# A change to a kernel

A Trainium2 kernel in Tile for eight cores. Each change is traced through the code before it is run; then its result is given, and at the end why.

## The inputs

From the reference program:

~~~python
D_MODEL = 2048
BATCH = 1
SEQ = 128
DEPTH = 1
DEC_BATCH = 1
DEC_SEQ = 512
PAST_LEN = 128
GRID_W = 64
N_HEADS = 8
QK_NOPE_DIM = 128
ROPE_DIM = 64
V_DIM = 128
KV_RANK = 256
ATTN_W = N_HEADS * V_DIM
CONV_W = D_MODEL - ATTN_W
CONV_K = 3
Q_COLS = N_HEADS * (QK_NOPE_DIM + ROPE_DIM)
IN_COLS = Q_COLS + KV_RANK + ROPE_DIM + 3 * CONV_W
D_FF = -(-8 * D_MODEL // (3 * 256)) * 256
Q_BLOCK = 128
ROPE_THETA = 10000.0
EPS = 1e-6
kernel_name = "hybrid_mla_shortconv_diffusion_step"
_drawn_inputs = setup_float32
def setup_float32(seed: int = 0) -> dict:
    key = jax.random.key(0)
    ks = jax.random.split(key, 24)
    f32 = jnp.float32
    def nrm(k, shape, s=1.0):
        return jax.random.normal(k, shape, f32) * s
    def gain(k, shape):
        return 1.0 + 0.05 * jax.random.normal(k, shape, f32)
    return {
        'x_prompt': nrm(ks[0], (BATCH, SEQ, D_MODEL)),
        'x_sample': nrm(ks[1], (DEC_BATCH, DEC_SEQ, D_MODEL)),
        'cache_ckv': nrm(ks[2], (DEC_BATCH, DEPTH, PAST_LEN, KV_RANK)),
        'cache_krope': nrm(ks[3], (DEC_BATCH, DEPTH, PAST_LEN, ROPE_DIM)),
        'c': nrm(ks[4], (DEC_BATCH, D_MODEL)),
        'c_ctx': nrm(ks[5], (D_MODEL,)),
        'w_ada': nrm(ks[6], (DEPTH, D_MODEL, 6 * D_MODEL), 0.5 * D_MODEL ** -0.5),
        'b_ada': nrm(ks[7], (DEPTH, 6 * D_MODEL), 0.02),
        'g_norm1': gain(ks[8], (DEPTH, D_MODEL)),
        'w_in': nrm(ks[9], (DEPTH, D_MODEL, IN_COLS), D_MODEL ** -0.5),
        'g_kv': gain(ks[10], (DEPTH, KV_RANK)),
        'w_uk': nrm(ks[11], (DEPTH, KV_RANK, N_HEADS, QK_NOPE_DIM), KV_RANK ** -0.5),
        'w_uv': nrm(ks[12], (DEPTH, KV_RANK, N_HEADS, V_DIM), KV_RANK ** -0.5),
        'w_conv': nrm(ks[13], (DEPTH, CONV_K, CONV_W), CONV_K ** -0.5),
        'g_attn_out': gain(ks[14], (DEPTH, ATTN_W)),
        'g_conv_out': gain(ks[15], (DEPTH, CONV_W)),
        'w_out': nrm(ks[16], (DEPTH, D_MODEL, D_MODEL), D_MODEL ** -0.5),
        'g_norm2': gain(ks[17], (DEPTH, D_MODEL)),
        'w_gate_up': nrm(ks[18], (DEPTH, D_MODEL, 2 * D_FF), D_MODEL ** -0.5),
        'w_down': nrm(ks[19], (DEPTH, D_FF, D_MODEL), D_FF ** -0.5),
        'g_final': gain(ks[20], (D_MODEL,)),
    }
def setup_float32(seed=0):
    import zlib
    import numpy as np
    out = dict(_drawn_inputs(seed))
    spreads = {}
    factors = {'cache_krope': 3.351, 'g_attn_out': 5.654, 'g_conv_out': 5.62, 'g_norm2': 4.099}
    for name, (base, spread) in spreads.items():
        noise = np.random.default_rng([zlib.crc32(name.encode()), seed]).standard_normal(out[name].shape)
        drawn = base * np.exp(spread * noise) if base else spread * noise
        out[name] = __import__('jax').numpy.asarray(drawn.astype(out[name].dtype))
    for name, factor in factors.items():
        out[name] = (out[name] * factor).astype(out[name].dtype)
    return out
def setup_inputs():
    return {k: jnp.asarray(v).astype(jnp.bfloat16) for k, v in setup_float32(0).items()}
~~~

## The kernel

This version passes the check below.

~~~python
import numpy as np
import ml_dtypes
from concourse import mybir
import concourse.bass as bass
BF = mybir.dt.bfloat16
F32 = mybir.dt.float32
AF = mybir.ActivationFunctionType
ALU = mybir.AluOpType
AX = mybir.AxisListType
EPS = 1e-6
ALL8 = ("core_a", "core_b", "hbm")
GROUPS = [list(range(8))]
SCALE = float((128 + 64) ** -0.5)
def input_shard_spec():
    return {
        "x_sample": (None, ALL8, None),
        "x_prompt": (None, ALL8, None),
        "g_norm1": (None, ALL8),
        "g_norm2": (None, ALL8),
        "g_attn_out": (None, ALL8),
        "g_conv_out": (None, ALL8),
        "w_conv": (None, None, ALL8),
        "w_uk": (None, None, ALL8, None),
        "w_uv": (None, None, ALL8, None),
        "w_out": (None, None, ALL8),
        "w_down": (None, ALL8, None),
    }
def _constants():
    bf = ml_dtypes.bfloat16
    ident = np.eye(128, dtype=np.float32)
    rot = np.zeros((128, 3, 64), np.float32)
    for d in range(32):
        rot[d + 32, 0, d] = -1.0
        rot[d, 0, d + 32] = 1.0
        rot[64 + d + 32, 1, d] = -1.0
        rot[64 + d, 1, d + 32] = 1.0
    for d in range(64):
        rot[64 + d, 2, d] = 1.0
    wide = np.zeros((128, 48), np.float32)
    for p in range(128):
        wide[p, 16 + p % 16] = 1.0
    selg = np.zeros((128, 2, 2, 128), np.float32)
    for r in range(8):
        for m in range(2):
            for g in range(2):
                selg[r * 4 + m * 2 + g, g, m, 16 * r:16 * r + 16] = 1.0
    cb = np.concatenate([ident, rot.reshape(128, 192), wide, selg.reshape(128, 512)], axis=1).astype(bf)
    rows = np.repeat(np.arange(8, dtype=np.float32), 64)
    cols = np.tile(np.arange(64, dtype=np.float32), 8)
    inv = (np.float32(10000.0) ** (-np.arange(16, dtype=np.float32) / np.float32(16))).astype(np.float32)
    ang = np.concatenate([rows[:, None] * inv, cols[:, None] * inv], axis=-1).astype(np.float32)
    cs, sn = np.cos(ang).T, np.sin(ang).T
    cf = np.zeros((128, 1024 + 128), np.float32)
    cf[0:64, 0:512] = np.concatenate([cs, cs], 0)
    cf[0:64, 512:1024] = np.concatenate([sn, sn], 0)
    p = np.arange(128)
    cf[:, 1024:] = (p[:, None] % 16 == p[None, :] % 16) / 2048.0
    return cb, cf
def kernel(tc, ins, outs):
    nc = tc.nc
    PE, ACT, DVE, PL, SP = nc.tensor, nc.scalar, nc.vector, nc.gpsimd, nc.sync
    cb_np, cf_np = _constants()
    cb_d = nc.inline_tensor(cb_np, name="cb_d")
    cf_d = nc.inline_tensor(cf_np, name="cf_d")
    def dep(inst, after):
        tc.add_manual_dep(inst.ins, after.ins.name,
                          mybir.DependencyInfo(mybir.DependencyClass.Sync, mybir.DependencyReason.DATA),
                          reason="pace")
    with tc.sbuf_pool(name="sb", bufs=1) as pool, \
         tc.psum_pool(name="psb", bufs=3) as psb, tc.psum_pool(name="pss", bufs=2) as pss, \
         tc.manual_schedule():
        top = [0]
        def at(name, shape, dt, off):
            return pool.tile(shape, dt, name=name, offset=off)
        def nbytes(shape, dt):
            n = 1
            for s in shape[1:]:
                n *= s
            n *= 4 if dt == F32 else 2
            return (n + 63) // 64 * 64
        class Region:
            def __init__(self, size):
                self.base = top[0]
                self.size = size
                top[0] += size
                self.cur = 0
            def reset(self):
                self.cur = 0
            def __call__(self, name, shape, dt):
                t = at(name, shape, dt, self.base + self.cur)
                self.cur += nbytes(shape, dt)
                assert self.cur <= self.size, (name, self.cur, self.size)
                return t
        def big():
            return psb.tile([128, 1024], F32, name="big")
        def small(shape, dt):
            return pss.tile(shape, dt, name="small")
        R1 = Region(47104)
        R1b = Region(32768)
        R2 = Region(46 * 1024)
        RM = Region(20480)
        RY = Region(20608)
        RP = Region(212800 - top[0])
        cb = RP("cb", [128, 880], BF)
        ident = cb[:, 0:128]
        rotm = cb[:, 128:320].rearrange("p (a d) -> p a d", a=3)
        wide = cb[:, 320:368]
        selg = cb[:, 368:880].rearrange("p (g m q) -> p g m q", g=2, m=2)
        ones_c = RP("ones_c", [128, 1], BF)
        ones_h = RP("ones_h", [8, 128], BF)
        ones_d = RP("ones_d", [8, 128], BF)
        mhalf = RP("mhalf", [128, 1], F32)
        eps_t = RP("eps_t", [128, 1], F32)
        vecT = RP("vecT", [128, 21], F32)
        xr = RP("xr", [128, 2, 8, 80], BF)
        sgc = RP("sgc", [128, 32], F32)
        cT = RP("cT", [128, 2, 16], BF)
        blk = RP("blk", [128, 2, 2, 2], F32)
        modg = RP("modg", [128, 8, 8], F32)
        modT = RP("modT", [128, 3, 2, 2], F32)
        g2c = RP("g2c", [128, 4], BF)
        g2row = RP("g2row", [4, 128], BF)
        g2all = RP("g2all", [32, 128], BF)
        G2 = RP("G2", [128, 2, 256], F32)
        gF = RP("gF", [128, 256], BF)
        gkv = RP("gkv", [80, 256], BF)
        st = RP("st", [128, 64], F32)
        wo = RP("wo", [128, 16, 256], BF)
        x2 = RP("x2", [128, 2, 640], F32)
        X2o = RP("X2o", [128, 5, 256], BF)
        Rn = RP("Rn", [128, 640], F32)
        rowc = RP("rowc", [1, 640], BF)
        rowa = RP("rowa", [1, 640], BF)
        rowy = RP("rowy", [1, 640], BF)
        rg_c = RP("rg_c", [8, 640], BF)
        rg_a = RP("rg_a", [8, 640], BF)
        rg_y = RP("rg_y", [8, 640], BF)
        crow = RP("crow", [32, 128], BF)
        cg = RP("cg", [128, 8, 2, 80], BF)
        yl0 = [RP("yl0A", [128, 384], BF), RP("yl0B", [128, 258], BF)]
        yl1 = RP("yl1", [128, 642], BF)
        sqt = RP("sqt", [128, 640], BF)
        bias = RP("bias", [128, 8], F32)
        ga2 = RP("ga2", [128, 2, 2], F32)
        cn_out = RP("cn_out", [128, 256], BF)
        kn_out = RP("kn_out", [128, 64], BF)
        ada1 = [R1(f"ada1_{a}", [128, 16, 256], BF) for a in range(2)]
        x_own = R1("x_own", [80, 2048], BF)
        xhat = R1("xhat", [80, 2048], BF)
        wckv = R1("wckv", [128, 16, 320], BF)
        wq = R1("wq", [128, 16, 256], BF)
        adaX = [ada1[0], ada1[1], at("ada_2", [128, 16, 256], BF, R1.base + 24576), at("ada_5", [128, 16, 256], BF, R1.base + 24576 + 10240)]
        ckT = at("ckT", [128, 2, 640], BF, R1.base + 16384 + 4096)
        hown = R1("hown", [128, 16, 80], BF)
        wcv = [R1b(f"wcv{i}", [128, 16, 128], BF) for i in range(3)]
        hg = [R1b(f"hg{i}", [128, 8, 4, 80], BF) for i in range(4)]
        TA = 384
        SEGA, SEGB = ((0, 384),), ((384, 512), (512, 640))
        mc = [RM("mcA", [128, 8, 384], BF), RM("mcB", [128, 8, 256], BF)]
        ma = [RM("maA", [128, 8, 384], BF), RM("maB", [128, 8, 256], BF)]
        yg0 = [RY("yg0A", [128, 8, 384], BF), RY("yg0B", [128, 8, 258], BF)]
        yg1 = RY("yg1", [128, 8, 642], BF)
        def tok(pair, r, lo, hi):
            return pair[0][:, r, lo:hi] if lo < TA else pair[1][:, r, lo - TA:hi - TA]
        rowsA = R2("rowsA", [14, 128], BF)
        rowsB = R2("rowsB", [7, 128], BF)
        ckc = R2("ckc", [128, 256], BF)
        krc = R2("krc", [128, 64], BF)
        wuk = R2("wuk", [128, 2, 128], BF)
        wuv = R2("wuv", [128, 2, 128], BF)
        ckcT = R2("ckcT", [128, 2, 128], BF)
        cn = R2("cn", [80, 256], BF)
        cnT = R2("cnT", [128, 2, 80], BF)
        qn = R2("qn", [128, 640], BF)
        qr = R2("qr", [64, 640], BF)
        tall = R2("tall", [128, 512], BF)
        kT = R2("kT", [128, 768], BF)
        krT = R2("krT", [64, 768], BF)
        krT_end = R2.cur
        V = R2("V", [128, 6, 128], BF)
        cos_f = R2("cos_f", [64, 1024], F32)
        cosT, sinT = cos_f[0:64, 0:512], cos_f[0:64, 512:1024]
        bsel = RP("bsel", [128, 128], F32)
        P = [R2(f"P{i}", [128, 640], BF) for i in range(5)]
        PT = R2("PT", [128, 5, 512], BF)
        PTp = R2("PTp", [128, 128], BF)
        xTo = R2("xTo", [128, 16, 80], BF)
        oa = [R2("oaA", [128, 384], BF), R2("oaB", [128, 256], BF)]
        cvr = R2("cvr", [128, 640], BF)
        cvs = [R2("cvsA", [128, 384], BF), R2("cvsB", [128, 256], BF)]
        ta = R2("ta", [64, 512], F32)
        tb = R2("tb", [64, 512], F32)
        us = R2("us", [128, 640], F32)
        zp = R2("zp", [128, 643], F32)
        yc = R2("yc", [128, 641], F32)
        pid = SP.partition_id()
        ACT.dma_start(out=x_own[0:64, :], in_=ins["x_sample"][0])
        ACT.dma_start(out=x_own[64:80, :], in_=ins["x_prompt"][0])
        ACT.dma_start(out=cb[:], in_=cb_d[:, :])
        PL.dma_start(out=crow[0:16, :], in_=ins["c_ctx"].rearrange("(k p) -> k p", p=128))
        PL.dma_start(out=crow[16:32, :], in_=ins["c"][0].rearrange("(k p) -> k p", p=128))
        ACT.preload_act_table_set("natural_log_exp_and_others")
        PL.memset(eps_t[:], EPS)
        PL.memset(mhalf[:], -0.5)
        PL.memset(ones_c[:], 1.0)
        PL.memset(ones_h[:], 1.0 / 1024)
        PL.memset(ones_d[:], 1.0 / 2048)
        PL.memset(zp[:, 0:1], 0.0)
        PL.memset(zp[:, 513:514], 0.0)
        PL.memset(zp[:, 642:643], 0.0)
        def ada_src(a, k0, k1):
            return ins["w_ada"][0, k0 * 128:k1 * 128, bass.ds(pid * 256 + a * 2048, 256)].rearrange("(k p) n -> p k n", p=128)
        GN1, BAD, GN2, GAT, GCV, WCV = 0, 2, 14, 16, 17, 18
        for a in (1, 0):
            for h in range(2):
                SP.dma_start(out=ada1[a][:, 8 * h:8 * h + 8, :], in_=ada_src(a, 8 * h, 8 * h + 8))
            if a == 1:
                SP.dma_start(out=rowsA[0:2, :], in_=ins["g_norm1"][0].rearrange("(m p) -> m p", p=128))
                b6 = ins["b_ada"][0].rearrange("(a q) -> a q", a=6)
                for m in range(2):
                    SP.dma_start(out=rowsA[2 + 6 * m:8 + 6 * m, :], in_=b6[:, bass.ds(pid * 256 + m * 128, 128)])
        def w_in_src(c0, n, dyn, k0=0, k1=16):
            c = bass.ds(pid * dyn + c0, n) if dyn else slice(c0, c0 + n)
            return ins["w_in"][0, k0 * 128:k1 * 128, c].rearrange("(k p) n -> p k n", p=128)
        def ld_wq(k0, k1):
            return SP.dma_start(out=wq[:, k0:k1, :], in_=w_in_src(0, 256, 192, k0, k1))
        ld_wq(0, 8)
        ld_wq(8, 12)
        def rsq(dst, src, tmp):
            n = src.shape[0]
            ACT.activation(tmp, src, AF.Ln, bias=eps_t[0:n, :])
            ACT.activation(dst, tmp, AF.Exp, scale=-0.5)
        def warm(n, cols=512):
            pw = small([128, 512], F32)
            for _ in range(n):
                PE.matmul(pw[:, 0:cols], lhsT=ident, rhs=cb[:, 0:cols], start=True, stop=True)
        ACT.activation(xhat[:], x_own[:], AF.Square, scale=float(2048 ** -0.5), accum_out=st[0:80, 0:1])
        rsq(st[0:80, 1:2], st[0:80, 0:1], st[0:80, 1:2])
        for h in range(2):
            px = small([128, 8, 80], BF)
            for k in range(8):
                PE.transpose(px[:, k, :], x_own[:, (8 * h + k) * 128:(8 * h + k + 1) * 128], ident[0:80, 0:80])
            DVE.tensor_copy(xTo[:, 8 * h:8 * h + 8, :], px[:])
        pt = small([128, 32], BF)
        PE.transpose(pt[:], crow[:], ident[0:32, 0:32])
        ACT.activation(sgc[:], pt[:], AF.Exp, scale=-1.0)
        DVE.tensor_scalar(xhat[:], x_own[:], st[0:80, 1:2], None, ALU.mult)
        DVE.tensor_scalar(sgc[:], sgc[:], 1.0, None, ALU.add)
        DVE.reciprocal(sgc[:], sgc[:])
        DVE.tensor_tensor(cT[:].rearrange("p g k -> p (g k)"), pt[:], sgc[:], ALU.mult)
        ACT.dma_start(out=rowsB[0:2, :], in_=ins["g_norm2"][0].rearrange("(m p) -> m p", p=128))
        ACT.dma_start(out=rowsB[2:3, :], in_=ins["g_attn_out"][:, :])
        ACT.dma_start(out=rowsB[3:4, :], in_=ins["g_conv_out"][:, :])
        ACT.dma_start(out=rowsB[4:7, :], in_=ins["w_conv"][0])
        pm = big()
        pmv = pm[:].rearrange("p (m x) -> p m x", m=2)
        def ada_mm(a, h):
            for m in range(2):
                for k in range(8 * h, 8 * h + 8):
                    PE.matmul(pmv[:, m, 2 * a:2 * a + 2], lhsT=ada1[a][:, k, m * 128:(m + 1) * 128], rhs=cT[:, :, k],
                              start=(k == 0), stop=(k == 15))
        for h in range(2):
            px = small([128, 8, 80], BF)
            for k in range(8):
                PE.transpose(px[:, k, :], xhat[:, (8 * h + k) * 128:(8 * h + k + 1) * 128], ident[0:80, 0:80])
            DVE.tensor_copy(hown[:, 8 * h:8 * h + 8, :], px[:])
        ada_mm(1, 0)
        ada_mm(1, 1)
        pt = small([128, 14], BF)
        PE.transpose(pt[:], rowsA[:], ident[0:14, 0:14])
        DVE.tensor_copy(vecT[:, 0:14], pt[:])
        ada_mm(0, 0)
        ada_mm(0, 1)
        warm(16)
        def bcol(a):
            return vecT[:, BAD:BAD + 12].rearrange("p (m a) -> p m a", m=2)[:, :, a].unsqueeze(2).broadcast_to([128, 2, 2])
        DVE.tensor_tensor(blk[:, :, 0, :], pmv[:, :, 2:4], bcol(1), ALU.add)
        DVE.scalar_tensor_tensor(blk[:, :, 0, :], blk[:, :, 0, :], 1.0,
                                 vecT[:, GN1:GN1 + 2].unsqueeze(2).broadcast_to([128, 2, 2]), ALU.add, ALU.mult)
        blk_done = DVE.tensor_tensor(blk[:, :, 1, :], pmv[:, :, 0:2], bcol(0), ALU.add)
        cc_cm = tc.collective(
            replica_groups=GROUPS, sems=20,
            shared_outs=[modg[:]] + [t[:] for t in hg] + [xr[:], cg[:], rg_c[:], rg_a[:], rg_y[:], g2all[:], X2o[:], yg1[:]]
            + [t[:] for t in mc + ma + yg0])
        cc = cc_cm.__enter__()
        sem = iter(cc.sems)
        def send(out, in_, **kw):
            s = next(sem)
            n = cc.remote_dma_broadcast_einops(out, in_, remote_sem=s, **kw)
            cc.wait_inc(s, n, acquire=[out])
        send(modg[:], blk[:].rearrange("p m a g -> p (m a g)"), repeat="R p x -> S p R x")
        mv = modg[:].rearrange("p r (m a g) -> p (r m) a g", m=2, a=2)
        mods = []
        for c in range(4):
            n = 4
            for g, lo, hi in ((1, 0, 64), (0, 64, 80)):
                k = 4 * c
                hv = hown[:, k:k + n, lo:hi]
                DVE.tensor_tensor(hv, hv, mv[:, k:k + n, 0, g].unsqueeze(2).broadcast_to([128, n, hi - lo]), ALU.mult)
                last = DVE.tensor_tensor(hv, hv, mv[:, k:k + n, 1, g].unsqueeze(2).broadcast_to([128, n, hi - lo]), ALU.add)
            mods.append(last)
            send(hg[c][:], hown[:, 4 * c:4 * c + 4, :], repeat="R p k t -> S p R k t")
        def ld_wckv(h, after):
            dep(SP.dma_start(out=wckv[:, 8 * h:8 * h + 8, :], in_=w_in_src(1536, 320, 0, 8 * h, 8 * h + 8)), after)
        ld_wckv(0, blk_done)
        dep(ld_wq(12, 16), mods[0])
        ld_wckv(1, mods[2])
        for h in range(2):
            PL.tensor_copy(wq[:, 8 * h:8 * h + 8, 192:256], wckv[:, 8 * h:8 * h + 8, 256:320])
        def ld_conv(i, after=None):
            for h in range(2):
                d = SP.dma_start(out=wcv[i][:, 8 * h:8 * h + 8, :], in_=w_in_src(1856 + 1024 * i, 128, 128, 8 * h, 8 * h + 8))
                if after is not None:
                    dep(d, after)
        ld_conv(2, mods[3])
        SP.dma_start(out=gkv[:], in_=ins["g_kv"][0:1, :].broadcast_to([80, 256]))
        SP.dma_start(out=cos_f[:], in_=cf_d[0:64, 0:1024])
        def hs(k, prompt):
            t = hg[k // 4]
            return t[:, :, k % 4, 64:80] if prompt else t[:, :, k % 4, 0:64]
        def step(ps, w, c0, k):
            PE.matmul(ps[:, 0:512], lhsT=w[:, k, c0:c0 + 128], rhs=hs(k, 0), start=(k == 0), stop=(k == 15))
            return PE.matmul(ps[:, 512:640], lhsT=w[:, k, c0:c0 + 128], rhs=hs(k, 1), start=(k == 0), stop=(k == 15))
        def part(ps, w, k0, k1, c0=0):
            for k in range(k0, k1):
                last = step(ps, w, c0, k)
            return last
        pq, pr = big(), big()
        pck = small([80, 256], F32)
        def ckv(k0, k1):
            for k in range(k0, k1):
                PE.matmul(pck[:], lhsT=hown[:, k, :], rhs=wckv[:, k, 0:256], start=(k == 0), stop=(k == 15))
        for c in range(3):
            part(pq, wq, 4 * c, 4 * c + 4)
            if c == 2:
                ckv(0, 8)
            part(pr, wq, 4 * c, 4 * c + 4, 128)
        part(pq, wq, 12, 16)
        pr_last = part(pr, wq, 12, 16, 128)
        pt = small([128, 7], BF)
        PE.transpose(pt[:], rowsB[:], ident[0:7, 0:7])
        DVE.tensor_copy(vecT[:, 14:21], pt[:])
        ACT.copy(qn[:], pq[:, 0:640])
        ACT.copy(tall[:], pr[:, 0:512])
        DVE.tensor_copy(qr[:, 512:640], pr[0:64, 512:640])
        DVE.tensor_copy(krT[:, 640:768], pr[64:128, 512:640])
        ld_conv(1, pr_last)
        SP.dma_start(out=ckc[:], in_=ins["cache_ckv"][0, 0])
        SP.dma_start(out=krc[:], in_=ins["cache_krope"][0, 0])
        SP.dma_start(out=wuk[:], in_=ins["w_uk"][0, :, 0, :].rearrange("(k p) n -> p k n", p=128))
        SP.dma_start(out=wuv[:], in_=ins["w_uv"][0, :, 0, :].rearrange("(k p) n -> p k n", p=128))
        ckv(8, 16)
        ACT.activation(cn[:], pck[:], AF.Square, scale=float(256 ** -0.5), accum_out=st[0:80, 2:3])
        rsq(st[0:80, 3:4], st[0:80, 2:3], st[0:80, 3:4])
        DVE.scalar_tensor_tensor(cn[:], pck[:], st[0:80, 3:4], gkv[:], ALU.mult, ALU.mult)
        pu = big()
        u_mid = part(pu, wcv[2], 0, 8)
        pcT = small([128, 2, 80], BF)
        for r in range(2):
            PE.transpose(pcT[:, r, :], cn[:, r * 128:(r + 1) * 128], ident[0:80, 0:80])
        cn_ev = DVE.tensor_copy(cnT[:], pcT[:])
        send(cg[:], cnT[:], repeat="R p k t -> S p R k t")
        send(xr[:], xTo[:], rearrange="R p (S k) t -> S p k R t")
        ld_conv(0, cn_ev)
        prot = small([64, 512], F32)
        PE.matmul(prot[:], lhsT=rotm[:, 0, :], rhs=tall[:], start=True, stop=True)
        DVE.tensor_tensor(ta[:], prot[:], sinT, ALU.mult)
        DVE.tensor_tensor(tb[:], tall[0:64, :], cosT, ALU.mult)
        DVE.tensor_tensor(qr[:, 0:512], ta[:], tb[:], ALU.add)
        part(pu, wcv[2], 8, 11)
        for r in range(2):
            DVE.tensor_copy(ckT[:, r, 0:512].rearrange("p (r t) -> p r t", r=8), cg[:, :, r, 0:64])
            DVE.tensor_copy(ckT[:, r, 512:640].rearrange("p (r t) -> p r t", r=8), cg[:, :, r, 64:80])
        pc = small([128, 3, 128], BF)
        for r in range(2):
            PE.transpose(pc[:, r, :], ckc[:, r * 128:(r + 1) * 128], ident)
        PE.transpose(pc[0:64, 2, :], krc[:], ident)
        DVE.tensor_copy(ckcT[:], pc[:, 0:2, :])
        DVE.tensor_copy(krT[:, 512:640], pc[0:64, 2, :])
        prot = small([128, 512], F32)
        PE.matmul(prot[:], lhsT=cb[:, 192:320], rhs=tall[:], start=True, stop=True)
        DVE.tensor_tensor(ta[:], prot[0:64, :], sinT, ALU.mult)
        DVE.tensor_tensor(tb[:], prot[64:128, :], cosT, ALU.mult)
        DVE.tensor_tensor(krT[:, 0:512], ta[:], tb[:], ALU.add)
        u_end = part(pu, wcv[2], 11, 16)
        ACT.copy(us[:], pu[:, 0:640])
        def ld_ada(a, buf, after):
            for h in range(2):
                dep(SP.dma_start(out=adaX[buf][:, 8 * h:8 * h + 8, :], in_=ada_src(a, 8 * h, 8 * h + 8)), after)
        ld_ada(2, 0, u_end)
        ld_ada(4, 1, u_end)
        def scores(i):
            s = big() if i < 4 else small([128, 512], F32)
            if i < 4:
                q0, segs = i * 128, ((0, 512), (512, 640))
            else:
                q0, segs = 512, ((640, 768),)
            o = segs[0][0]
            for a, b in segs:
                PE.matmul(s[:, a - o:b - o], lhsT=qn[:, q0:q0 + 128], rhs=kT[:, a:b], start=True, stop=False)
                PE.matmul(s[:, a - o:b - o], lhsT=qr[:, q0:q0 + 128], rhs=krT[:, a:b], start=False, stop=True)
            n = segs[-1][1] - o
            c = 8 + 4 * i
            DVE.reduce_max(st[:, c:c + 1], s[:, 0:n], axis=AX.X)
            DVE.tensor_scalar(st[:, c + 1:c + 2], st[:, c:c + 1], -SCALE, None, ALU.mult)
            ACT.activation(P[i][:, 0:n], s[:, 0:n], AF.Exp, bias=st[:, c + 1:c + 2], scale=SCALE, accum_out=st[:, c + 2:c + 3])
        def snorm(i):
            n, c = (640 if i < 4 else 128), 8 + 4 * i
            DVE.reciprocal(st[:, c + 3:c + 4], st[:, c + 2:c + 3])
            DVE.tensor_scalar(P[i][:, 0:n], P[i][:, 0:n], st[:, c + 3:c + 4], None, ALU.mult)
        def transp(i):
            if i < 4:
                pp = small([128, 5, 128], BF)
                for t in range(5):
                    PE.transpose(pp[:, t, :], P[i][:, t * 128:(t + 1) * 128], ident)
                ACT.copy(PT[:, :, i * 128:(i + 1) * 128], pp[:])
            else:
                pp = small([128, 128], BF)
                PE.transpose(pp[:], P[4][:, 0:128], ident)
                ACT.copy(PTp[:], pp[:])
        pk = big()
        for r in range(2):
            PE.matmul(pk[:, 0:512], lhsT=wuk[:, r, :], rhs=ckT[:, r, 0:512], start=(r == 0), stop=(r == 1))
        for r in range(2):
            PE.matmul(pk[:, 512:640], lhsT=wuk[:, r, :], rhs=ckcT[:, r, :], start=(r == 0), stop=(r == 1))
        for r in range(2):
            PE.matmul(pk[:, 640:768], lhsT=wuk[:, r, :], rhs=ckT[:, r, 512:640], start=(r == 0), stop=(r == 1))
        ACT.copy(kT[:], pk[:, 0:768])
        pcg = big()
        g_mid = part(pcg, wcv[1], 0, 4)
        pv = big()
        for i in range(6):
            for r in range(2):
                l = ckcT[:, r, :] if i == 4 else ckT[:, r, (0 if i < 4 else 512) + (i % 5) * 128:(0 if i < 4 else 512) + (i % 5) * 128 + 128]
                PE.matmul(pv[:, i * 128:(i + 1) * 128], lhsT=l, rhs=wuv[:, r, :], start=(r == 0), stop=(r == 1))
        ACT.copy(V[:].rearrange("p i d -> p (i d)"), pv[:, 0:768])
        scores(0)
        part(pcg, wcv[1], 4, 9)
        scores(1)
        snorm(0)
        g_end = part(pcg, wcv[1], 9, 16)
        transp(0)
        ld_ada(3, 2, g_mid)
        for h in range(2):
            dep(SP.dma_start(out=wo[:, 8 * h:8 * h + 8, :], in_=ins["w_out"][0, 1024 * h:1024 * h + 1024, :].rearrange("(k p) n -> p k n", p=128)), g_end)
        guG = at("guG", [128, 16, 256], BF, R1b.base + 4096)
        guU = at("guU", [128, 16, 256], BF, R1b.base + 12288)
        def gu_src(i, c0, n, k0, k1):
            return ins["w_gate_up"][0, k0 * 128:k1 * 128, bass.ds(pid * 704 + i * 5632 + c0, n)].rearrange("(k p) n -> p k n", p=128)
        for h in range(2):
            SP.dma_start(out=guG[:, 8 * h:8 * h + 8, :], in_=gu_src(0, 0, 256, 8 * h, 8 * h + 8))
        DVE.tensor_tensor(zp[:, 1:513], pcg[:, 0:512], us[:, 0:512], ALU.mult)
        DVE.tensor_tensor(zp[:, 514:642], pcg[:, 512:640], us[:, 512:640], ALU.mult)
        scores(2)
        snorm(1)
        ACT.activation(yc[:], zp[:, 0:641], AF.Copy, scale=vecT[:, WCV:WCV + 1])
        def rowsum(row, sqs):
            pw = small([1, 512], F32)
            pw2 = small([1, 128], F32)
            for i, q in enumerate(sqs):
                PE.matmul(pw[:], lhsT=ones_c[:], rhs=q[:, 0:512], start=(i == 0), stop=(i == len(sqs) - 1))
                PE.matmul(pw2[:], lhsT=ones_c[:], rhs=q[:, 512:640], start=(i == 0), stop=(i == len(sqs) - 1))
            ev = ACT.copy(row[:, 0:512], pw[:])
            DVE.tensor_copy(row[:, 512:640], pw2[:])
            return ev
        def ada_run(pm, n, buf):
            for m in range(2):
                for k in range(16):
                    PE.matmul(pm[:, m, n, :], lhsT=adaX[buf][:, k, m * 128:(m + 1) * 128], rhs=cT[:, :, k],
                              start=(k == 0), stop=(k == 15))
        def ada_fin(pm, n, a):
            return DVE.tensor_tensor(modT[:, n, :, :], pm[:, :, n, :], bcol(a), ALU.add)
        pbg = big()
        part(pbg, wcv[0], 0, 5)
        transp(1)
        snorm(2)
        DVE.scalar_tensor_tensor(yc[:], zp[:, 1:642], vecT[:, WCV + 1:WCV + 2], yc[:], ALU.mult, ALU.add)
        DVE.scalar_tensor_tensor(yc[:], zp[:, 2:643], vecT[:, WCV + 2:WCV + 3], yc[:], ALU.mult, ALU.add)
        part(pbg, wcv[0], 5, 10)
        transp(2)
        part(pbg, wcv[0], 10, 16)
        gcv = vecT[:, GCV:GCV + 1]
        DVE.tensor_tensor(cvr[:, 0:384], pbg[:, 0:384], yc[:, 0:384], ALU.mult)
        DVE.tensor_scalar(cvs[0][:], cvr[:, 0:384], gcv, None, ALU.mult)
        DVE.tensor_tensor(cvr[:, 384:512], pbg[:, 384:512], yc[:, 384:512], ALU.mult)
        DVE.tensor_tensor(cvr[:, 512:640], pbg[:, 512:640], yc[:, 513:641], ALU.mult)
        DVE.tensor_scalar(cvs[1][:], cvr[:, 384:640], gcv, None, ALU.mult)
        for i in range(2):
            send(mc[i][:], cvs[i][:], repeat="R p t -> S p R t")
        ACT.activation(sqt[:], cvr[:], AF.Square)
        scores(3)
        scores(4)
        po = big()
        def pv_mm(lo, hi):
            for t in range(5):
                PE.matmul(po[:, lo:hi], lhsT=V[:, t, :], rhs=PT[:, t, lo:hi], start=(t == 0), stop=(t == 4))
        gat = vecT[:, GAT:GAT + 1]
        pv_mm(0, 384)
        snorm(4)
        snorm(3)
        DVE.tensor_scalar(oa[0][:], po[:, 0:384], gat, None, ALU.mult)
        rowsum(rowc, [sqt])
        send(rg_c[:], rowc[:], repeat="R p t -> S (R p) t")
        send(ma[0][:], oa[0][:], repeat="R p t -> S p R t")
        pmb = big()
        pm = pmb[:, 0:12].rearrange("p (m n g) -> p m n g", m=2, n=3)
        ada_run(pm, 0, 0)
        transp(4)
        ada_run(pm, 1, 1)
        transp(3)
        ada_run(pm, 2, 2)
        for n, a in enumerate((2, 4, 3)):
            ada_fin(pm, n, a)
        warm(2)
        pv_mm(384, 512)
        PE.matmul(po[:, 512:640], lhsT=V[:, 5, :], rhs=PTp[:], start=True, stop=True)
        ACT.activation(cvr[:], po[:, 0:640], AF.Square)
        DVE.tensor_scalar(oa[1][:], po[:, 384:640], gat, None, ALU.mult)
        pc = small([128, 2, 128], BF)
        for r in range(2):
            PE.transpose(pc[:, r, :], ckT[:, r, 512:640], ident)
        DVE.tensor_copy(cn_out[:], pc[:].rearrange("p r n -> p (r n)"))
        pc = small([128, 64], BF)
        PE.transpose(pc[:], krT[:, 640:768], ident[0:64, 0:64])
        DVE.tensor_copy(kn_out[:], pc[:])
        R2.cur = krT_end
        Rb = R2("Rb", [128, 2, 640], F32)
        U = R2("U", [128, 2, 640], F32)
        Tc = R2("Tc", [128, 640], F32)
        Ty = R2("Ty", [128, 640], F32)
        v0 = R2("v0", [128, 640], F32)
        gs2 = R2("gs2", [128, 2, 2], F32)
        vv = R2("vv", [128, 640], F32)
        x2b = R2("x2b", [128, 2, 640], BF)
        X2t = R2("X2t", [128, 5, 256], BF)
        sqy = [R2(f"sqy{m}", [128, 640], BF) for m in range(2)]
        def rstd(dst, rg, ones):
            for lo, hi in ((0, 512), (512, 640)):
                pb = small([128, hi - lo], F32)
                PE.matmul(pb[:], lhsT=ones[:], rhs=rg[:, lo:hi], start=True, stop=True)
                ACT.activation(dst[:, lo:hi], pb[:], AF.Ln, bias=eps_t[:])
            ACT.activation(dst, dst, AF.Exp, scale=-0.5)
        def wout(ps, m, src, base, segs, r0=0, r1=8):
            for r in range(r0, r1):
                w = wo[:, base + r, m * 128:(m + 1) * 128]
                for lo, hi in segs:
                    PE.matmul(ps[:, lo:hi], lhsT=w, rhs=tok(src, r, lo, hi), start=(r == 0 and not (lo == 384 and len(segs) == 3)),
                              stop=(r == 7 and not (lo == 0 and len(segs) == 3)))
        groups = ((1, 0, 512), (0, 512, 640))
        def seg(ap, g):
            return ap.rearrange("p (r t) -> p r t", r=8)
        def conv_fin(m, pa):
            DVE.tensor_tensor(U[:, m, :], pa[:, 0:640], Rb[:, 1, :], ALU.mult)
        def xv(m, g):
            return xr[:, m, :, 0:64] if g else xr[:, m, :, 64:80]
        def x2_out(m):
            ACT.activation(sqy[m][:], x2[:, m, :], AF.Square)
            ACT.copy(x2b[:, m, :], x2[:, m, :])
        DVE.scalar_tensor_tensor(modT[:, 1, :, :], modT[:, 1, :, :], 1.0,
                                 vecT[:, GN2:GN2 + 2].unsqueeze(2).broadcast_to([128, 2, 2]), ALU.add, ALU.mult)
        DVE.tensor_tensor(gs2[:], modT[:, 0, :, :], modT[:, 1, :, :], ALU.mult)
        DVE.tensor_copy(yl0[1][:, 256:258], modT[:, 2, 0, :])
        DVE.tensor_copy(yl1[:, 640:642], modT[:, 2, 1, :])
        pa = big()
        wout(pa, 0, mc, 8, SEGA)
        rowa_ev = rowsum(rowa, [cvr])
        send(rg_a[:], rowa[:], repeat="R p t -> S (R p) t")
        send(ma[1][:], oa[1][:], repeat="R p t -> S p R t")
        wout(pa, 0, mc, 8, SEGB)
        rstd(Rb[:, 1, :], rg_c, ones_h)
        conv_fin(0, pa)
        for g, lo, hi in groups:
            DVE.scalar_tensor_tensor(seg(Tc[:, lo:hi], g), seg(U[:, 0, lo:hi], g), modT[:, 0, 0, g:g + 1], xv(0, g), ALU.mult, ALU.add)
        for g, lo, hi in groups:
            DVE.tensor_scalar(Ty[:, lo:hi], Tc[:, lo:hi], modT[:, 1, 0, g:g + 1], None, ALU.mult)
        pa1 = big()
        wout(pa1, 1, mc, 8, SEGA)
        rstd(Rb[:, 0, :], rg_a, ones_h)
        pa0 = big()
        wout(pa0, 0, ma, 0, SEGA)
        wout(pa0, 0, ma, 0, SEGB)
        wout(pa1, 1, mc, 8, SEGB)
        for b, segs in ((0, ((1, 0, 384),)), (1, ((1, 384, 512), (0, 512, 640)))):
            lo, hi = segs[0][1], segs[-1][2]
            DVE.tensor_tensor(v0[:, lo:hi], pa0[:, lo:hi], Rb[:, 0, lo:hi], ALU.mult)
            for g, a, e in segs:
                y0_ev = DVE.scalar_tensor_tensor(yl0[b][:, a - lo:e - lo], v0[:, a:e], gs2[:, 0, g:g + 1], Ty[:, a:e], ALU.mult, ALU.add)
            send(yg0[b][:], yl0[b][:], repeat="R p t -> S p R t")
        conv_fin(1, pa1)
        pa = big()
        wout(pa, 1, ma, 0, SEGA + SEGB)
        DVE.tensor_tensor(vv[:], pa[:, 0:640], Rb[:, 0, :], ALU.mult)
        DVE.tensor_tensor(vv[:], vv[:], U[:, 1, :], ALU.add)
        for g, lo, hi in groups:
            DVE.scalar_tensor_tensor(seg(x2[:, 1, lo:hi], g), seg(vv[:, lo:hi], g), modT[:, 0, 1, g:g + 1], xv(1, g), ALU.mult, ALU.add)
        for g, lo, hi in groups:
            y1_ev = DVE.tensor_scalar(yl1[:, lo:hi], x2[:, 1, lo:hi], modT[:, 1, 1, g:g + 1], None, ALU.mult)
        send(yg1[:], yl1[:], repeat="R p t -> S p R t")
        x2_out(1)
        for g, lo, hi in groups:
            DVE.scalar_tensor_tensor(x2[:, 0, lo:hi], v0[:, lo:hi], modT[:, 0, 0, g:g + 1], Tc[:, lo:hi], ALU.mult, ALU.add)
        x2_out(0)
        R1.reset()
        wd4 = at("wd4", [128, 2048], BF, R1b.base + 20480)
        R1b.cur = 24576
        wd5 = R1b("wd5", [128, 2, 512], BF)
        wd03 = R1("wd03", [128, 4, 2048], BF)
        guB = R1("guB", [128, 16, 960], BF)
        wd = [wd03[:, t, :] for t in range(4)] + [wd4[:]]
        dep(SP.dma_start(out=adaX[3][:, 0:8, :], in_=ada_src(5, 0, 8)), rowa_ev)
        for h in range(2):
            dep(SP.dma_start(out=guU[:, 8 * h:8 * h + 8, :], in_=gu_src(1, 0, 256, 8 * h, 8 * h + 8)), y0_ev)
        dep(SP.dma_start(out=adaX[3][:, 8:16, :], in_=ada_src(5, 8, 16)), y1_ev)
        SP.dma_start(out=bsel[:], in_=cf_d[:, 1024:1152])
        SP.dma_start(out=gF[:], in_=bass.AP(tensor=ins["g_final"], offset=0, ap=[[256, 8], [0, 16], [1, 256]]))
        SP.dma_start(out=outs[2][0, 0], in_=cn_out[:])
        SP.dma_start(out=outs[3][0, 0], in_=kn_out[:])
        def ld_guB(h, after):
            for i in range(2):
                dep(SP.dma_start(out=guB[:, 4 * h:4 * h + 4, 512 * i:512 * i + 448], in_=gu_src(i, 256, 448, 4 * h, 4 * h + 4)), after)
        RM.reset()
        act = RM("act", [128, 6, 640], BF)
        R2.cur = krT_end
        tg = [R2(f"tg{i}", [128, 640], F32) for i in range(2)]
        tu = [R2(f"tu{i}", [128, 640], F32) for i in range(2)]
        sg = [R2(f"sg{i}", [128, 640], BF) for i in range(2)]
        def gu_w(kind, k, i):
            if kind == 2:
                return guB[:, k, 384:512]
            if i < 2:
                return (guG, guU)[kind][:, k, i * 128:(i + 1) * 128]
            return guB[:, k, 512 * kind + (i - 2) * 128:512 * kind + (i - 1) * 128]
        YS = (((0, 384),), ((384, 512), (512, 642)))
        def ffn_mm(ps, kind, i, m, part=None):
            for b in (part,):
                for r in range(8):
                    k = 2 * r + m
                    w = gu_w(kind, k, i)
                    s, e = (m == 0 and r == 0), (m == 1 and r == 7)
                    if m == 1:
                        PE.matmul(ps[:, 0:512], lhsT=w, rhs=yg1[:, r, 0:512], start=s, stop=e)
                        last = PE.matmul(ps[:, 512:642], lhsT=w, rhs=yg1[:, r, 512:642], start=s, stop=e)
                    else:
                        for lo, hi in (YS[0] + YS[1] if b is None else YS[b]):
                            last = PE.matmul(ps[:, lo:hi], lhsT=w, rhs=tok(yg0, r, lo, hi), start=(s and lo != 384), stop=e)
            return last
        def ffn_out(i, pg, pu, n):
            b = i % 2
            u0 = 128 - n
            DVE.tensor_tensor(tg[b][0:n, :], pg[0:n, 0:640], Rn[0:n, :], ALU.mult)
            DVE.tensor_copy(bias[0:n, 4 * b:4 * b + 2], pg[0:n, 640:642])
            DVE.tensor_copy(bias[0:n, 4 * b + 2:4 * b + 4], pu[u0:128, 640:642])
            for g, lo, hi in groups:
                ACT.activation(sg[b][0:n, lo:hi], tg[b][0:n, lo:hi], AF.Silu, bias=bias[0:n, 4 * b + g:4 * b + g + 1])
            DVE.tensor_tensor(tu[b][0:n, :], pu[u0:128, 0:640], Rn[u0:128, :], ALU.mult)
            for g, lo, hi in groups:
                DVE.scalar_tensor_tensor(act[0:n, i, lo:hi], tu[b][0:n, lo:hi], bias[0:n, 4 * b + 2 + g:4 * b + 3 + g],
                                         sg[b][0:n, lo:hi], ALU.add, ALU.mult)
        pre = [big(), big(), big()]
        for b in range(2):
            ffn_mm(pre[0], 0, 0, 0, b)
            ffn_mm(pre[2], 0, 1, 0, b)
        ffn_mm(pre[1], 1, 0, 0)
        pms = small([128, 1, 2, 2], F32)
        ada_run(pms[:].rearrange("p n m g -> p m n g"), 0, 3)
        DVE.tensor_tensor(g2c[:].rearrange("p (m g) -> p m g", m=2), pms[:, 0, :, :], bcol(5), ALU.add)
        rowy_ev = rowsum(rowy, sqy)
        send(rg_y[:], rowy[:], repeat="R p t -> S (R p) t")
        for h in range(4):
            ld_guB(h, y1_ev if h == 0 else rowy_ev)
        PL.tensor_copy(guB[:, :, 448:512], guB[:, :, 896:960])
        ffn_mm(pre[0], 0, 0, 1)
        rstd(Rn[:], rg_y, ones_d)
        ACT.preload_act_table_set("silu_and_others")
        ffn_mm(pre[1], 1, 0, 1)
        ffn_out(0, pre[0], pre[1], 128)
        def x2o(j):
            px = small([128, 2, 128], BF)
            for m in range(2):
                PE.transpose(px[:, m, :], x2b[:, m, j * 128:(j + 1) * 128], ident)
            DVE.tensor_copy(X2t[:, j, :], px[:].rearrange("p m n -> p (m n)"))
        for i in range(1, 5):
            if i == 1:
                pgs = [pre[2], big()]
                ffn_mm(pgs[0], 0, 1, 1)
            else:
                pgs = [big(), big()]
                for m in range(2):
                    ffn_mm(pgs[0], 0, i, m)
            x2o(i - 1)
            if i == 4:
                x2o(4)
                send(X2o[:], X2t[:], rearrange="R (S t) j n -> S (R t) j n")
            for m in range(2):
                f_last = ffn_mm(pgs[1], 1, i, m)
            ffn_out(i, pgs[0], pgs[1], 128)
            if i == 1:
                for t in range(5):
                    dep(SP.dma_start(out=wd[t], in_=ins["w_down"][0, t * 128:(t + 1) * 128, :]), f_last)
                for n in range(2):
                    SP.dma_start(out=wd5[64 * n:64 * n + 64, :, :],
                                 in_=ins["w_down"][0, 640:704, :].rearrange("p (h n q) -> n p h q", h=2, n=2)[n])
            if i == 1:
                pt = small([4, 128], BF)
                PE.transpose(pt[:], g2c[:], ident)
                DVE.tensor_copy(g2row[:], pt[:])
                send(g2all[:], g2row[:], repeat="R p n -> S (R p) n")
            if i == 3:
                for g in range(2):
                    pg = small([128, 256], F32)
                    for m in range(2):
                        PE.matmul(pg[:, 128 * m:128 * m + 128], lhsT=selg[0:32, g, m, :], rhs=g2all[:], start=True, stop=True)
                    ACT.copy(G2[:, g, :], pg[:])
        p5 = big()
        for m in range(2):
            ffn_mm(p5, 2, 5, m)
        ffn_out(5, p5, p5, 64)
        DVE.tensor_copy(act[64:128, 5, :], act[0:64, 5, :])
        ACT.preload_act_table_set("natural_log_exp_and_others")
        cc_cm.__exit__(None, None, None)
        Gj = [at(f"Gj{j}", [128, 2048], BF, R1b.base + 4096 * j) for j in range(5)]
        Yj = [at(f"Yj{j}", [128, 8, 256], BF, R1.base + 16384 + 4096 * j) for j in range(5)]
        RY.reset()
        Sj = [RY(f"Sj{j}", [128, 2048], BF) for j in range(5)]
        zt = [at(f"zt{i}", [128, 256], F32, R2.base + i * 1024) for i in range(2)]
        zs = [at(f"zs{i}", [128, 256], F32, R2.base + 2048 + i * 1024) for i in range(2)]
        yo = [at(f"yo{i}", [128, 256], BF, R2.base + 4096 + i * 512) for i in range(2)]
        cc_cm = tc.collective(replica_groups=GROUPS, sems=16, shared_outs=[t[:] for t in Gj] + [t[:] for t in Yj])
        cc = cc_cm.__enter__()
        sem = iter(cc.sems)
        def down(j, h):
            pd = [big(), big()] if (j, h) == (4, 1) else [big()] * 2
            o = [0, 0] if (j, h) == (4, 1) else [0, 512]
            def pair(first):
                for n in range(2):
                    PE.matmul(pd[n][:, o[n]:o[n] + 512], lhsT=act[64 * n:64 * n + 64, 5, j * 128:(j + 1) * 128],
                              rhs=wd5[64 * n:64 * n + 64, h, :], start=first, stop=not first, tile_position=(64 * n, 0))
            if j > 0:
                pair(True)
            for n in range(2):
                for t in range(5):
                    c0 = h * 1024 + n * 512
                    PE.matmul(pd[n][:, o[n]:o[n] + 512], lhsT=act[:, t, j * 128:(j + 1) * 128], rhs=wd[t][:, c0:c0 + 512],
                              start=(t == 0 and j == 0), stop=(t == 4 and j > 0))
            if j == 0:
                pair(False)
            c0 = h * 1024
            S = Sj[j]
            if (j, h) == (4, 1):
                for n in range(2):
                    c = c0 + n * 512
                    ACT.copy(S[:, c:c + 512], pd[n][:, 0:512])
                    send(Gj[j][:, c:c + 512], S[:, c:c + 512], rearrange="R (S t) n -> S (R t) n")
            else:
                ACT.copy(S[:, c0:c0 + 512], pd[0][:, 0:512])
                DVE.tensor_copy(S[:, c0 + 512:c0 + 1024], pd[0][:, 512:1024])
                send(Gj[j][:, c0:c0 + 1024], S[:, c0:c0 + 1024], rearrange="R (S t) n -> S (R t) n")
        def fin_a(j):
            b = j % 2
            pz = small([128, 256], F32)
            for b in range(2):
                for q in range(4):
                    c = 2 * q + b
                    PE.matmul(pz[32 * q:32 * q + 32, :], lhsT=wide[:, 16 * (1 - b):16 * (1 - b) + 32], rhs=Gj[j][:, c * 256:(c + 1) * 256],
                              start=(b == 0), stop=(b == 1), tile_position=(0, 32 * q))
            b = j % 2
            g = 1 if j < 4 else 0
            DVE.tensor_tensor(zt[b][:], pz[:], G2[:, g, :], ALU.mult)
            DVE.tensor_tensor(zt[b][:], zt[b][:], X2o[:, j, :], ALU.add)
            ACT.activation(zs[b][:], zt[b][:], AF.Square, accum_out=st[:, 32 + j:33 + j])
        def fin_b(j):
            b = j % 2
            pq = small([128, 1], F32)
            PE.matmul(pq[:], lhsT=bsel[:], rhs=st[:, 32 + j:33 + j], start=True, stop=True)
            rsq(st[:, 48 + j:49 + j], pq[:], st[:, 40 + j:41 + j])
            DVE.scalar_tensor_tensor(yo[b][:], zt[b][:], st[:, 48 + j:49 + j], gF[:], ALU.mult, ALU.mult)
            send(Yj[j][:], yo[b][:], repeat="R (c t) n -> S (R t) c n", sizes={"c": 8})
            dst = outs[1][0, j * 128:(j + 1) * 128, :] if j < 4 else outs[0][0]
            SP.dma_start(out=dst, in_=Yj[j][:].rearrange("p c n -> p (c n)"))
        for j in range(5):
            down(j, 0)
            if j > 0:
                fin_a(j - 1)
            down(j, 1)
            if j > 0:
                fin_b(j - 1)
        fin_a(4)
        fin_b(4)
        cc_cm.__exit__(None, None, None)
~~~

## The check

Each version is built for the chip and then run in the instruction-level simulator with its race detector on. The run must end, and the outputs must be finite and agree with the reference within bounds. A version can fail by a data race, a semaphore race, a deadlock, NaN or inf, wrong values, a read of memory that it has not written, or a refusal by the build. The simulator fills memory that was never written with NaN and refuses most reads of bytes that still belong to an earlier tile. Tile gives a tile its slot at its first write; tiles of one tag take their slots in the order in which the code first writes them, while other ready work may be reordered; a deadlock over slots is found when the kernel is built.

## Change 1, to the kernel above

~~~diff
--- before.py
+++ after.py
@@ -454,14 +454,14 @@
         scores(2)
         snorm(1)
         ACT.activation(yc[:], zp[:, 0:641], AF.Copy, scale=vecT[:, WCV:WCV + 1])
-        def rowsum(row, sqs):
+        def rowsum(row, sqs, eng):
             pw = small([1, 512], F32)
             pw2 = small([1, 128], F32)
             for i, q in enumerate(sqs):
                 PE.matmul(pw[:], lhsT=ones_c[:], rhs=q[:, 0:512], start=(i == 0), stop=(i == len(sqs) - 1))
                 PE.matmul(pw2[:], lhsT=ones_c[:], rhs=q[:, 512:640], start=(i == 0), stop=(i == len(sqs) - 1))
             ev = ACT.copy(row[:, 0:512], pw[:])
-            DVE.tensor_copy(row[:, 512:640], pw2[:])
+            (eng.copy if eng is ACT else eng.tensor_copy)(row[:, 512:640], pw2[:])
             return ev
         def ada_run(pm, n, buf):
             for m in range(2):
@@ -482,13 +482,12 @@
         gcv = vecT[:, GCV:GCV + 1]
         DVE.tensor_tensor(cvr[:, 0:384], pbg[:, 0:384], yc[:, 0:384], ALU.mult)
         DVE.tensor_scalar(cvs[0][:], cvr[:, 0:384], gcv, None, ALU.mult)
+        send(mc[0][:], cvs[0][:], repeat="R p t -> S p R t")
+        scores(3)
         DVE.tensor_tensor(cvr[:, 384:512], pbg[:, 384:512], yc[:, 384:512], ALU.mult)
         DVE.tensor_tensor(cvr[:, 512:640], pbg[:, 512:640], yc[:, 513:641], ALU.mult)
         DVE.tensor_scalar(cvs[1][:], cvr[:, 384:640], gcv, None, ALU.mult)
-        for i in range(2):
-            send(mc[i][:], cvs[i][:], repeat="R p t -> S p R t")
-        ACT.activation(sqt[:], cvr[:], AF.Square)
-        scores(3)
+        send(mc[1][:], cvs[1][:], repeat="R p t -> S p R t")
         scores(4)
         po = big()
         def pv_mm(lo, hi):
@@ -496,24 +495,24 @@
                 PE.matmul(po[:, lo:hi], lhsT=V[:, t, :], rhs=PT[:, t, lo:hi], start=(t == 0), stop=(t == 4))
         gat = vecT[:, GAT:GAT + 1]
         pv_mm(0, 384)
+        ACT.activation(sqt[:], cvr[:], AF.Square)
+        snorm(3)
         snorm(4)
-        snorm(3)
         DVE.tensor_scalar(oa[0][:], po[:, 0:384], gat, None, ALU.mult)
-        rowsum(rowc, [sqt])
-        send(rg_c[:], rowc[:], repeat="R p t -> S (R p) t")
-        send(ma[0][:], oa[0][:], repeat="R p t -> S p R t")
         pmb = big()
         pm = pmb[:, 0:12].rearrange("p (m n g) -> p m n g", m=2, n=3)
         ada_run(pm, 0, 0)
-        transp(4)
         ada_run(pm, 1, 1)
         transp(3)
+        transp(4)
         ada_run(pm, 2, 2)
         for n, a in enumerate((2, 4, 3)):
             ada_fin(pm, n, a)
-        warm(2)
         pv_mm(384, 512)
         PE.matmul(po[:, 512:640], lhsT=V[:, 5, :], rhs=PTp[:], start=True, stop=True)
+        rowsum(rowc, [sqt], ACT)
+        send(rg_c[:], rowc[:], repeat="R p t -> S (R p) t")
+        send(ma[0][:], oa[0][:], repeat="R p t -> S p R t")
         ACT.activation(cvr[:], po[:, 0:640], AF.Square)
         DVE.tensor_scalar(oa[1][:], po[:, 384:640], gat, None, ALU.mult)
         pc = small([128, 2, 128], BF)
@@ -562,12 +561,15 @@
         DVE.tensor_copy(yl0[1][:, 256:258], modT[:, 2, 0, :])
         DVE.tensor_copy(yl1[:, 640:642], modT[:, 2, 1, :])
         pa = big()
-        wout(pa, 0, mc, 8, SEGA)
-        rowa_ev = rowsum(rowa, [cvr])
+        wout(pa, 0, mc, 8, SEGA, 0, 4)
+        rowa_ev = rowsum(rowa, [cvr], DVE)
         send(rg_a[:], rowa[:], repeat="R p t -> S (R p) t")
         send(ma[1][:], oa[1][:], repeat="R p t -> S p R t")
+        for h in range(2):
+            dep(SP.dma_start(out=adaX[3][:, 8 * h:8 * h + 8, :], in_=ada_src(5, 8 * h, 8 * h + 8)), rowa_ev)
+        wout(pa, 0, mc, 8, SEGA, 4, 8)
+        rstd(Rb[:, 1, :], rg_c, ones_h)
         wout(pa, 0, mc, 8, SEGB)
-        rstd(Rb[:, 1, :], rg_c, ones_h)
         conv_fin(0, pa)
         for g, lo, hi in groups:
             DVE.scalar_tensor_tensor(seg(Tc[:, lo:hi], g), seg(U[:, 0, lo:hi], g), modT[:, 0, 0, g:g + 1], xv(0, g), ALU.mult, ALU.add)
@@ -589,6 +591,9 @@
         conv_fin(1, pa1)
         pa = big()
         wout(pa, 1, ma, 0, SEGA + SEGB)
+        pms = small([128, 1, 2, 2], F32)
+        ada_run(pms[:].rearrange("p n m g -> p m n g"), 0, 3)
+        DVE.tensor_tensor(g2c[:].rearrange("p (m g) -> p m g", m=2), pms[:, 0, :, :], bcol(5), ALU.add)
         DVE.tensor_tensor(vv[:], pa[:, 0:640], Rb[:, 0, :], ALU.mult)
         DVE.tensor_tensor(vv[:], vv[:], U[:, 1, :], ALU.add)
         for g, lo, hi in groups:
@@ -607,10 +612,8 @@
         wd03 = R1("wd03", [128, 4, 2048], BF)
         guB = R1("guB", [128, 16, 960], BF)
         wd = [wd03[:, t, :] for t in range(4)] + [wd4[:]]
-        dep(SP.dma_start(out=adaX[3][:, 0:8, :], in_=ada_src(5, 0, 8)), rowa_ev)
         for h in range(2):
             dep(SP.dma_start(out=guU[:, 8 * h:8 * h + 8, :], in_=gu_src(1, 0, 256, 8 * h, 8 * h + 8)), y0_ev)
-        dep(SP.dma_start(out=adaX[3][:, 8:16, :], in_=ada_src(5, 8, 16)), y1_ev)
         SP.dma_start(out=bsel[:], in_=cf_d[:, 1024:1152])
         SP.dma_start(out=gF[:], in_=bass.AP(tensor=ins["g_final"], offset=0, ap=[[256, 8], [0, 16], [1, 256]]))
         SP.dma_start(out=outs[2][0, 0], in_=cn_out[:])
@@ -661,10 +664,7 @@
             ffn_mm(pre[0], 0, 0, 0, b)
             ffn_mm(pre[2], 0, 1, 0, b)
         ffn_mm(pre[1], 1, 0, 0)
-        pms = small([128, 1, 2, 2], F32)
-        ada_run(pms[:].rearrange("p n m g -> p m n g"), 0, 3)
-        DVE.tensor_tensor(g2c[:].rearrange("p (m g) -> p m g", m=2), pms[:, 0, :, :], bcol(5), ALU.add)
-        rowy_ev = rowsum(rowy, sqy)
+        rowy_ev = rowsum(rowy, sqy, DVE)
         send(rg_y[:], rowy[:], repeat="R p t -> S (R p) t")
         for h in range(4):
             ld_guB(h, y1_ev if h == 0 else rowy_ev)
~~~

### Trace

1. Hunks in order.
   - `rowsum` gains `eng`, which picks the engine for the 128-column tail copy.
   - `send(mc[0])` moves ahead of `scores(3)`, which moves ahead of the second half of `cvr`/`cvs[1]`. `send(mc[1])` follows.
   - `sqt` moves after `pv_mm(0, 384)`. `snorm` and `transp` 3 and 4 swap order, `warm(2)` goes, and `rowsum(rowc)` with the `rg_c` and `ma[0]` sends moves after the last `po` matmul.
   - `wout(pa, 0, mc, 8, SEGA)` splits 0..4 and 4..8 around `rowsum(rowa)`. Both `adaX[3]` loads come here, and `rstd(Rb[:, 1, :])` precedes SEGB.
   - `pms`, `ada_run(…, 3)` and `g2c` move before `vv`. The old loads and the old `pms` block go.

2. `rowsum` call sites: `rowsum(rowc, [sqt], ACT)`, `rowsum(rowa, [cvr], DVE)`, `rowsum(rowy, sqy, DVE)`. No two-argument call remains. `ACT` is the same local object on both sides of `eng is ACT`, so `copy` goes to ScalarE and `tensor_copy` to VectorE. ScalarE may read fp32 from PSUM and write bf16 to SBUF. `pw` and `pw2` are separate small tiles, hence separate banks.

3. Does the early `scores(3)` starve the `big` slots? There are three slots of 4096 bytes (two banks each). When s3 is first written, `pcg` has been read by both `zp` multiplies, and s0, s1 and s2 each have an earlier `Exp` on ACT as last reader. Only `pbg` must be live, so s3 finds a slot. On DVE the order is `cvr[0:384]`, `cvs[0]`, `reduce_max`, then the remaining `pbg` reads. `reduce_max` needs PE's s3, and s3 needs no later `pbg` read. No cycle.

4. Later `big` tiles: `po` and `pmb` follow s3 and `pbg`, all of whose readers stand earlier in the text. `pmb` is last read by `ada_fin`, and `po` by the `cvr` Square and `oa[1]`, both before `pa`. `pa` is released by `conv_fin(0, pa)` before `pa1`. `pa1` and `pa0` are then live together, and the next `pa` makes three at most. Each allocation has its releasing reader earlier in program order.

5. `small` has two slots. The new order is s4, pp(3), pp(4), `pw`+`pw2`, `pc`, `pc`, `pw`+`pw2`, two `pb`, two `pb`, `pms`, then `pw`+`pw2`. Each pair is read by ACT or DVE before the next pair is first written. `pms` is read by the `g2c` add directly after its matmuls. The dropped `warm` tile had no reader, so no wait is lost.

6. Does the split of `wout` break accumulation? For SEGA alone, `start=(r == 0 and not (lo == 384 and len(segs) == 3))` is True only at r=0, and stop comes at r=7. Between r=3 and r=4 PE runs `rowsum` into small banks, which clears bits only there. SEGB's `start` on 384:512 clears the bits of `pa`'s first bank, as the Trainium skill states for `first_mm` over a whole 2 KiB bank. SEGA's r=7 has already been issued by then, and matmuls keep program order. Columns 0:384 keep their data.

7. `po` likewise: `pv_mm(0, 384)` is complete before `pv_mm(384, 512)` starts in the same bank. DVE reads 0:384 for `oa[0]` between them; Tile orders that same-bank pair.

8. `sqt` and `cvr`: `ACT.activation(sqt[:], cvr[:], AF.Square)` now follows all three DVE writes of `cvr`. The overwrite `ACT.activation(cvr[:], po[:, 0:640], AF.Square)` still comes after it. `rowsum(rowc)` reads `sqt`, which nothing else writes.

9. The 3/4 swap: `snorm` uses st columns 22 and 23 for i=3 and 26 and 27 for i=4. `transp(3)` fills `PT[:, :, 384:512]` and `transp(4)` fills `PTp`, both before `pv_mm(384, 512)` and the `PTp` matmul. All columns are written before being read.

10. Do the `adaX[3]` bytes belong to something live at the earlier load? R1 offsets: ada1 0..16384, x_own to 20480, xhat to 24576, wckv to 34816, wq to 43008, hown to 45568. ada_5 sits at 24576+10240 = 34816 and is 8192 bytes, ending at 43008: exactly `wq`. The last `wq` read is `part(pr, wq, 12, 16, 128)`, long before. ada_2 (24576..32768) and ckT (20480..23040) do not touch it.

11. Its other end: `guB` covers 16384..47104, with 1920 bytes per k, so k=9..13 overlap ada_5. The first `guB` write depends on `y1_ev`. On DVE, `y1` follows `vv`, which follows the `g2c` add, which needs `ada_run(…, 3)`. Tile's release of ada_5 also follows that `ada_run`. The removed `y1_ev` wait on the second half had delayed a load only; nothing else in those bytes needed it.

12. Could SP stall on `rowa_ev` in a cycle? `rowa_ev` is an ACT copy behind PE's `rowsum`, which needs `mc[0]` data, `cvr` and `wo`. `wo` is queued on SP earlier. PE reaches `ada_run(…, 3)` after `rowa_ev`, so the load is already released. No loop.

13. Sends: the sequence of `next(sem)` is still mc0, mc1, rg_c, ma0, rg_a, ma1, yg0 twice, and so on: 19 of 20. Each semaphore serves one send. Every core runs the same text. The `rg_c` send precedes `rstd(…, rg_c, …)`, and `ma[0]` precedes its `wout` on `pa0`. The body of `wait_inc` is not shown.

14. Does the later `ma[0]` send lose its source? oaA is at R2 30144..30912. `vv` occupies 28160..30720 and `x2b` 30720..33280. `vv` needs `pa` from the `ma` matmuls, so it comes after this core's own copy of `ma[0]` has arrived, and Tile holds `vv` for the send's read of `oa`. `Rb` at 10176..15296 lies over V and cos_f, whose readers precede `rstd`. This suspicion closes.

15. Weighing: no fault found. The riskiest new access is the early `adaX[3]` load over `wq`, closed by `part(pr, wq, 12, 16, 128)` lying far ahead of it, with `guB` held behind `ada_run`. Residual doubt rests on the unseen collective helper. The version is expected to pass.

Verdict before the run: it passes the check (chance of passing: 88 in 100).

### Result

The version passed the check.

## Why change 1 passed

A near version read memory that it had not written, or went out of bounds:

~~~text
concourse.bass_interp.WorkerFailure: Worker process crashed during simulation: 1 (exit code 1), 2 (exit code 1), 3 (exit code 1), 4 (exit code 1), 5 (exit code 1), 6 (exit code 1), 7 (exit code 1), 8 (exit code 1)
Worker 1 raised RuntimeError: Attempt to read data for sbuf tensor ada_5_152 (id: 52) accessed memory that's potentially conflicting with
- wq_150 (line 74, id: 50)
(The other workers' errors are in this exception's `raised`, and on stderr.)
~~~

From that version to this one:

~~~diff
--- before.py
+++ after.py
@@ -566,4 +566,6 @@
         send(rg_a[:], rowa[:], repeat="R p t -> S (R p) t")
         send(ma[1][:], oa[1][:], repeat="R p t -> S p R t")
+        for h in range(2):
+            dep(SP.dma_start(out=adaX[3][:, 8 * h:8 * h + 8, :], in_=ada_src(5, 8 * h, 8 * h + 8)), rowa_ev)
         wout(pa, 0, mc, 8, SEGA, 4, 8)
         rstd(Rb[:, 1, :], rg_c, ones_h)
@@ -611,6 +613,4 @@
         guB = R1("guB", [128, 16, 960], BF)
         wd = [wd03[:, t, :] for t in range(4)] + [wd4[:]]
-        for h in range(2):
-            dep(SP.dma_start(out=adaX[3][:, 8 * h:8 * h + 8, :], in_=ada_src(5, 8 * h, 8 * h + 8)), rowa_ev)
         for h in range(2):
             dep(SP.dma_start(out=guU[:, 8 * h:8 * h + 8, :], in_=gu_src(1, 0, 256, 8 * h, 8 * h + 8)), y0_ev)
~~~

The change moves the read of `adaX[3]` from behind the `pre` matmuls to just after `wout(pa, 1, ma, 0, SEGA + SEGB)`. `ada_5` has a fixed place, 34816 to 43008 in R1, exactly the bytes of `wq`. Until a load of `ada_5` is issued, those bytes are still `wq`'s.

The line that keeps it right is the pair of loads `dep(SP.dma_start(out=adaX[3][:, 8 * h:8 * h + 8, :], ...), rowa_ev)`. It now stands straight after the `ma[1]` send, ahead of `ada_run(pms[:]..., 0, 3)`. The load is therefore the writer that the matmuls wait for.

In the near version the same loop stood after `guB` was made, below the moved `ada_run`. The `dep` on `rowa_ev` only delays the load; it does not place it ahead of the read. The reader then had no earlier write of `ada_5`, and all eight workers crashed; the one error printed, worker 1's, names `ada_5_152` as conflicting with `wq_150`. The rule comes from the check's text: most reads of bytes that still belong to an earlier tile are refused.

The other end holds too: `guB`'s overlapping blocks, k 9 to 13, wait for `rowy_ev`, which comes later in the code than that `ada_run`.

The trace in hindsight. Steps 10 to 12 decided the case: they place `ada_5` on `wq`, put `guB` after the read, and find the load released before `ada_run`. The trace guarded mainly against a load that comes too early over `wq`. The near version shows the opposite danger, a read before the load, which step 12 touches only in passing, without saying that the load stands first in the code. The pass settles, for the simulator, the slot orders of steps 3 to 5 and the collective helper that step 13 left open as not shown. The behaviour on a chip was not run.

To carry over. When a read is moved earlier in a kernel with fixed-offset tiles that share bytes, check that the load of that tile also stands earlier in the code than the read; an extra dependency on the load does not put it there.
